# GLA gate path: gate-logit job moved later in the schedule, early release of its PSUM slot through a new semaphore, two row-sum semaphores merged into one

A Trainium2 kernel in raw Bass, reviewed for correctness before it was run.

## The reference

~~~python
import jax, jax.numpy as jnp
from jax import lax
import numpy as np
D_MODEL = 1024
BATCH = 1
SEQ = 512
DEPTH = 1
GRID_W = 64
CTX_LEN = 256
D_FF = 2816
MACARON_WEIGHT = 0.5
S5_WIDTH = 512
S5_GROUP = 16
S5_GROUPS = S5_WIDTH // S5_GROUP
S5_STATE = 64
GLA_HEADS = 4
GLA_DK = 64
GLA_DV = 128
GLA_KEY = GLA_HEADS * GLA_DK
GLA_VAL = GLA_HEADS * GLA_DV
GLA_GATE_RANK = 16
GLA_GATE_NORM = 16.0
GLA_CHUNK = 64
N_DIR = 2
N_BRANCH = 2
N_MOD = 9
RMS_EPS = 1e-6
D_IN = S5_WIDTH + 2 * GLA_KEY + 2 * GLA_VAL + N_DIR * GLA_GATE_RANK + N_BRANCH * D_MODEL
kernel_name = 'hybrid_s5_gla_macaron_dit_layer'
f32 = jnp.float32
def rms_norm(x, g):
    xf = x.astype(f32)
    y = xf * lax.rsqrt(jnp.mean(xf * xf, axis=-1, keepdims=True) + RMS_EPS)
    return (y * g.astype(f32)).astype(x.dtype)
def modulate(h, shift, scale):
    return h * (1 + scale) + shift
def swiglu(h, w_gate, w_up, w_down):
    return (jax.nn.silu(h @ w_gate) * (h @ w_up)) @ w_down
def ffn_sublayer(t, shift, scale, gate, norm_g, w_gate, w_up, w_down):
    h = modulate(rms_norm(t, norm_g), shift, scale)
    return t + gate * (MACARON_WEIGHT * swiglu(h, w_gate, w_up, w_down))
def to_col_major(t, rows):
    b, l, ch = t.shape
    return t.reshape(b, rows, GRID_W, ch).swapaxes(1, 2).reshape(b, l, ch)
def from_col_major(t, rows):
    b, l, ch = t.shape
    return t.reshape(b, GRID_W, rows, ch).swapaxes(1, 2).reshape(b, l, ch)
def _linear_recurrence(e1, e2):
    a1, b1 = e1
    a2, b2 = e2
    return a1 * a2, a2 * b1 + b2
def s5_scan(bu, lam_bar, h0):
    bu = bu.at[:, 0].add(lam_bar * h0)
    a = jnp.broadcast_to(lam_bar, bu.shape)
    _, h = lax.associative_scan(_linear_recurrence, (a, bu), axis=1)
    return h
def s5_discretise(lam_re, lam_im, log_dt, b_re, b_im):
    lam = lax.complex(jnp.minimum(lam_re.astype(f32), -1e-4), lam_im.astype(f32))
    dt = jnp.exp(log_dt.astype(f32))[:, None]
    lam_bar = jnp.exp(lam * dt)
    b = lax.complex(b_re.astype(f32), b_im.astype(f32))
    b_bar = ((lam_bar - 1.0) / lam)[..., None] * b
    return lam_bar, b_bar
def s5_branch(u_lat, u_ctx, lam_re, lam_im, log_dt, b_re, b_im, c_re, c_im, d_skip, glu_w, glu_b, need_ctx):
    def grouped(u):
        b, l, _ = u.shape
        return u.astype(f32).reshape(b, l, S5_GROUPS, S5_GROUP)
    def finish(y, u):
        b, l = u.shape[:2]
        y = y.reshape(b, l, S5_WIDTH) + d_skip.astype(f32) * u.astype(f32)
        y = jax.nn.gelu(y)
        y = y * jax.nn.sigmoid(y @ glu_w.astype(f32) + glu_b.astype(f32))
        return y.astype(u.dtype)
    bsz = u_lat.shape[0]
    ul, uc = grouped(u_lat), grouped(u_ctx)
    y_l = jnp.zeros(ul.shape, f32)
    y_c = jnp.zeros(uc.shape, f32)
    for d in range(N_DIR):
        lam_bar, b_bar = s5_discretise(lam_re[d], lam_im[d], log_dt[d], b_re[d], b_im[d])
        c_mat = lax.complex(c_re[d].astype(f32), c_im[d].astype(f32))
        bu_l = jnp.einsum('blgc,gpc->blgp', ul.astype(jnp.complex64), b_bar)
        bu_c = jnp.einsum('blgc,gpc->blgp', uc.astype(jnp.complex64), b_bar)
        if d == 1:
            bu_l, bu_c = jnp.flip(bu_l, 1), jnp.flip(bu_c, 1)
        h_c = s5_scan(bu_c, lam_bar, jnp.zeros((bsz, S5_GROUPS, S5_STATE), jnp.complex64))
        h_l = s5_scan(bu_l, lam_bar, h_c[:, -1])
        r_l = jnp.einsum('blgp,gcp->blgc', h_l, c_mat).real
        y_l = y_l + (jnp.flip(r_l, 1) if d == 1 else r_l)
        if need_ctx:
            r_c = jnp.einsum('blgp,gcp->blgc', h_c, c_mat).real
            y_c = y_c + (jnp.flip(r_c, 1) if d == 1 else r_c)
    return finish(y_l, u_lat), (finish(y_c, u_ctx) if need_ctx else None)
def gla_chunked(q, k, v, g, s0):
    bsz, nh, l, dk = q.shape
    dv = v.shape[-1]
    n = l // GLA_CHUNK
    q, k, g = [t.reshape(bsz, nh, n, GLA_CHUNK, dk) for t in (q, k, g)]
    v = v.reshape(bsz, nh, n, GLA_CHUNK, dv)
    gc = jnp.cumsum(g, axis=3)
    g_ref = gc[:, :, :, GLA_CHUNK // 2:GLA_CHUNK // 2 + 1]
    g_last = gc[:, :, :, -1:]
    scores = jnp.einsum('bhnid,bhnjd->bhnij', q * jnp.exp(gc - g_ref), k * jnp.exp(g_ref - gc))
    upto_i = jnp.tril(jnp.ones((GLA_CHUNK, GLA_CHUNK), dtype=bool))
    scores = jnp.where(upto_i, scores, 0.0)
    o_intra = jnp.einsum('bhnij,bhnje->bhnie', scores, v)
    kv = jnp.einsum('bhnjd,bhnje->bhnde', k * jnp.exp(g_last - gc), v)
    decay = jnp.exp(g_last[:, :, :, 0])
    def step(s, inp):
        dec, kv_n = inp
        return dec[..., None] * s + kv_n, s
    s_final, s_start = lax.scan(step, s0, (jnp.moveaxis(decay, 2, 0), jnp.moveaxis(kv, 2, 0)))
    s_start = jnp.moveaxis(s_start, 0, 2)
    o_inter = jnp.einsum('bhnid,bhnde->bhnie', q * jnp.exp(gc), s_start)
    return (o_intra + o_inter).reshape(bsz, nh, l, dv), s_final
def gla_branch(q_l, k_l, v_l, r_l, glr_l, q_c, k_c, v_c, r_c, glr_c, gate_up, gate_b, norm_g, need_ctx):
    def heads(t, dh):
        b, l, _ = t.shape
        return t.astype(f32).reshape(b, l, GLA_HEADS, dh).transpose(0, 2, 1, 3)
    def log_decay(glr, d):
        z = glr[..., d * GLA_GATE_RANK:(d + 1) * GLA_GATE_RANK] @ gate_up[d] + gate_b[d]
        return heads(jax.nn.log_sigmoid(z.astype(f32)) / GLA_GATE_NORM, GLA_DK)
    def readout(o, r):
        o = o.transpose(0, 2, 1, 3)
        o = o * lax.rsqrt(jnp.mean(o * o, axis=-1, keepdims=True) + RMS_EPS)
        o = o * norm_g.astype(f32).reshape(GLA_HEADS, GLA_DV)
        b, l = o.shape[:2]
        return (o.reshape(b, l, GLA_VAL) * jax.nn.silu(r.astype(f32))).astype(r.dtype)
    scale = GLA_DK ** -0.5
    lat = (heads(q_l, GLA_DK) * scale, heads(k_l, GLA_DK), heads(v_l, GLA_DV))
    cx = (heads(q_c, GLA_DK) * scale, heads(k_c, GLA_DK), heads(v_c, GLA_DV))
    bsz = q_l.shape[0]
    o_l = jnp.zeros(lat[2].shape, f32)
    o_c = jnp.zeros(cx[2].shape, f32)
    for d in range(N_DIR):
        seq_l = lat + (log_decay(glr_l, d),)
        seq_c = cx + (log_decay(glr_c, d),)
        if d == 1:
            seq_l = tuple(jnp.flip(t, 2) for t in seq_l)
            seq_c = tuple(jnp.flip(t, 2) for t in seq_c)
        oc_d, s_ctx = gla_chunked(*seq_c, jnp.zeros((bsz, GLA_HEADS, GLA_DK, GLA_DV), f32))
        ol_d, _ = gla_chunked(*seq_l, s_ctx)
        o_l = o_l + (jnp.flip(ol_d, 2) if d == 1 else ol_d)
        if need_ctx:
            o_c = o_c + (jnp.flip(oc_d, 2) if d == 1 else oc_d)
    return readout(o_l, r_l), (readout(o_c, r_c) if need_ctx else None)
def token_mixing(h_lat, h_ctx, w_in, s5_lambda_re, s5_lambda_im, s5_log_dt, s5_b_re, s5_b_im, s5_c_re, s5_c_im,
                 s5_d, s5_glu_w, s5_glu_b, s5_out, gla_gate_up, gla_gate_b, gla_norm, gla_out, w_o, rows, need_ctx):
    sizes = (S5_WIDTH, GLA_KEY, GLA_KEY, GLA_VAL, GLA_VAL, N_DIR * GLA_GATE_RANK, D_MODEL, D_MODEL)
    points = np.cumsum(sizes)[:-1].tolist()
    u_l, q_l, k_l, v_l, r_l, glr_l, ga_l, gb_l = jnp.split(h_lat @ w_in, points, axis=-1)
    u_c, q_c, k_c, v_c, r_c, glr_c, ga_c, gb_c = jnp.split(h_ctx @ w_in, points, axis=-1)
    ya_l, ya_c = s5_branch(u_l, u_c, s5_lambda_re, s5_lambda_im, s5_log_dt, s5_b_re, s5_b_im,
                           s5_c_re, s5_c_im, s5_d, s5_glu_w, s5_glu_b, need_ctx)
    q_l, k_l, v_l, r_l, glr_l = [to_col_major(t, rows) for t in (q_l, k_l, v_l, r_l, glr_l)]
    yb_l, yb_c = gla_branch(q_l, k_l, v_l, r_l, glr_l, q_c, k_c, v_c, r_c, glr_c,
                            gla_gate_up, gla_gate_b, gla_norm, need_ctx)
    yb_l = from_col_major(yb_l, rows)
    def merge(ya, yb, ga, gb):
        return (jax.nn.sigmoid(ga) * (ya @ s5_out) + jax.nn.sigmoid(gb) * (yb @ gla_out)) @ w_o
    y_ctx = merge(ya_c, yb_c, ga_c, gb_c) if need_ctx else None
    return merge(ya_l, yb_l, ga_l, gb_l), y_ctx
def setup_inputs(seed: int = 0) -> dict:
    key = jax.random.key(seed)
    ks = iter(jax.random.split(key, 40))
    def nrm(shape, scale):
        return jax.random.normal(next(ks), shape, f32) * scale
    L, D, F = DEPTH, D_MODEL, D_FF
    G, P, C = S5_GROUPS, S5_STATE, S5_GROUP
    lam_im = jnp.broadcast_to(jnp.pi * jnp.arange(P, dtype=f32), (L, N_DIR, G, P)) + nrm((L, N_DIR, G, P), 0.01)
    log_dt = jax.random.uniform(next(ks), (L, N_DIR, G), f32, float(np.log(1e-3)), float(np.log(1e-1)))
    return {
        'x': nrm((BATCH, SEQ, D), 1.0),
        'c': nrm((BATCH, D), 1.0),
        'ctx': nrm((BATCH, CTX_LEN, D), 1.0),
        'c_ctx': nrm((D,), 1.0),
        'ada_w': nrm((L, D, N_MOD * D), D ** -0.5),
        'ada_b': nrm((L, N_MOD * D), 0.02),
        'ffn1_norm': 1.0 + nrm((L, D), 0.02),
        'ffn1_w_gate': nrm((L, D, F), D ** -0.5),
        'ffn1_w_up': nrm((L, D, F), D ** -0.5),
        'ffn1_w_down': nrm((L, F, D), F ** -0.5),
        'mix_norm': 1.0 + nrm((L, D), 0.02),
        'w_in': nrm((L, D, D_IN), D ** -0.5),
        's5_lambda_re': -0.5 + nrm((L, N_DIR, G, P), 0.01),
        's5_lambda_im': lam_im,
        's5_log_dt': log_dt,
        's5_b_re': nrm((L, N_DIR, G, P, C), (2 * C) ** -0.5),
        's5_b_im': nrm((L, N_DIR, G, P, C), (2 * C) ** -0.5),
        's5_c_re': nrm((L, N_DIR, G, C, P), (2 * P) ** -0.5),
        's5_c_im': nrm((L, N_DIR, G, C, P), (2 * P) ** -0.5),
        's5_d': nrm((L, S5_WIDTH), 1.0),
        's5_glu_w': nrm((L, S5_WIDTH, S5_WIDTH), S5_WIDTH ** -0.5),
        's5_glu_b': nrm((L, S5_WIDTH), 0.02),
        's5_out': nrm((L, S5_WIDTH, D), S5_WIDTH ** -0.5),
        'gla_gate_up': nrm((L, N_DIR, GLA_GATE_RANK, GLA_KEY), GLA_GATE_RANK ** -0.5),
        'gla_gate_b': nrm((L, N_DIR, GLA_KEY), 0.1),
        'gla_norm': 1.0 + nrm((L, GLA_VAL), 0.02),
        'gla_out': nrm((L, GLA_VAL, D), GLA_VAL ** -0.5),
        'w_o': nrm((L, D, D), D ** -0.5),
        'ffn2_norm': 1.0 + nrm((L, D), 0.02),
        'ffn2_w_gate': nrm((L, D, F), D ** -0.5),
        'ffn2_w_up': nrm((L, D, F), D ** -0.5),
        'ffn2_w_down': nrm((L, F, D), F ** -0.5),
        'final_norm': 1.0 + nrm((D,), 0.02),
    }
def reference(x, c, ctx, c_ctx, ada_w, ada_b, ffn1_norm, ffn1_w_gate, ffn1_w_up, ffn1_w_down, mix_norm, w_in,
              s5_lambda_re, s5_lambda_im, s5_log_dt, s5_b_re, s5_b_im, s5_c_re, s5_c_im, s5_d, s5_glu_w, s5_glu_b,
              s5_out, gla_gate_up, gla_gate_b, gla_norm, gla_out, w_o, ffn2_norm, ffn2_w_gate, ffn2_w_up,
              ffn2_w_down, final_norm):
    rows = x.shape[1] // GRID_W
    for i in range(DEPTH):
        last = i == DEPTH - 1
        ml = jnp.split((jax.nn.silu(c) @ ada_w[i] + ada_b[i])[:, None, :], N_MOD, axis=-1)
        mc = jnp.split((jax.nn.silu(c_ctx) @ ada_w[i] + ada_b[i])[None, None, :], N_MOD, axis=-1)
        x = ffn_sublayer(x, ml[0], ml[1], ml[2], ffn1_norm[i], ffn1_w_gate[i], ffn1_w_up[i], ffn1_w_down[i])
        ctx = ffn_sublayer(ctx, mc[0], mc[1], mc[2], ffn1_norm[i], ffn1_w_gate[i], ffn1_w_up[i], ffn1_w_down[i])
        h_lat = modulate(rms_norm(x, mix_norm[i]), ml[3], ml[4])
        h_ctx = modulate(rms_norm(ctx, mix_norm[i]), mc[3], mc[4])
        y_lat, y_ctx = token_mixing(h_lat, h_ctx, w_in[i], s5_lambda_re[i], s5_lambda_im[i], s5_log_dt[i],
                                    s5_b_re[i], s5_b_im[i], s5_c_re[i], s5_c_im[i], s5_d[i], s5_glu_w[i],
                                    s5_glu_b[i], s5_out[i], gla_gate_up[i], gla_gate_b[i], gla_norm[i],
                                    gla_out[i], w_o[i], rows, not last)
        x = x + ml[5] * y_lat
        x = ffn_sublayer(x, ml[6], ml[7], ml[8], ffn2_norm[i], ffn2_w_gate[i], ffn2_w_up[i], ffn2_w_down[i])
        if not last:
            ctx = ctx + mc[5] * y_ctx
            ctx = ffn_sublayer(ctx, mc[6], mc[7], mc[8], ffn2_norm[i], ffn2_w_gate[i], ffn2_w_up[i], ffn2_w_down[i])
    return rms_norm(x, final_norm)
_drawn_inputs = setup_inputs
def setup_inputs(seed=0):
    import zlib
    import numpy as np
    out = dict(_drawn_inputs(seed))
    spreads = {}
    factors = {'ffn1_norm': 7.55,
     'mix_norm': 5.651,
     's5_lambda_re': 64.0,
     's5_lambda_im': 26.904,
     's5_log_dt': 35.312,
     's5_b_re': 37.24,
     's5_b_im': 37.472,
     's5_c_re': 38.136,
     's5_c_im': 41.208,
     's5_glu_b': 200.0,
     'gla_gate_b': 3.466,
     'gla_norm': 27.009,
     'ffn2_norm': 25.507,
     'final_norm': 19.828,
     's5_glu_w': 2.881}
    for name, (base, spread) in spreads.items():
        noise = np.random.default_rng([zlib.crc32(name.encode()), seed]).standard_normal(out[name].shape)
        drawn = base * np.exp(spread * noise) if base else spread * noise
        out[name] = __import__('jax').numpy.asarray(drawn.astype(out[name].dtype))
    for name, factor in factors.items():
        out[name] = (out[name] * factor).astype(out[name].dtype)
    return out
~~~

## The kernel before

This version passed the check below.

Parts that the change does not touch are left out, as marked.

~~~python
from contextlib import ExitStack
import math
import numpy as np
import concourse.bass as bass
from concourse import mybir
F32 = mybir.dt.float32
F32R = mybir.dt.float32r
I32 = mybir.dt.int32
ALU = mybir.AluOpType
ACT = mybir.ActivationFunctionType
AX = mybir.AxisListType
P = 128
D = 1024
KD = D // P
FF = 2816
NL, NC = 512, 256
NT = NL + NC
EPS = 1e-6
G, GC, SP5 = 32, 16, 64
W5 = G * GC
NDIR = 2
DG = NDIR * G
CH = 8
NCH = NT // CH
LCH = NL // CH
SUP = 8
HEADS, DK, DV = 4, 64, 128
KEY, VAL = HEADS * DK, HEADS * DV
RANK = 16
LC = 64
GRID_W = 64
ROWS = NL // GRID_W
C_U, C_Q, C_K, C_V, C_R, C_G = 0, 512, 768, 1024, 1536, 2048
C_GA, C_GB = 2080, 3104
SEG = 4
NSEG = FF // P // SEG
TAIL = FF // P - NSEG * SEG
SLOTS = 4
USEG = 2 * SEG + 4
FFN_UNITS = NSEG * USEG + 2 * TAIL + 4
# ... lines 41 to 68 left out
BATCHES = G // 8
# ... lines 70 to 72 left out
PAIRS = (FF // P - SEG) // 2
LAST_AHEAD = 6
LAST_ORDER = [("down", 0, e) for e in range(KD)] + [("down", 1, e) for e in range(LAST_AHEAD)] + [("sum", 0, 0)] +\
    [("down", 1, e) for e in range(LAST_AHEAD, KD)] + [("sum", 1, 0)]
LAST_BANKS = (4, 6, 2, 0)
FFN2_JOBS = SEG0_JOBS + KD * (PAIRS - 1) + len(LAST_ORDER)
HT = NL // 2
PLAIN = KD // 2
HK = KD // 2
PRODUCTS = ("p1", "p7", "p6", "p4", "p5", "p2", "p3")
NPROD = len(PRODUCTS)
RAW_BLOCK = {"p1": (0, 0), "p4": (1, 1), "p2": (0, 1)}
SUMS = ("p7", "p5", "p6", "p3")
SUMS_FOR = {"p7": 1, "p6": 4, "p5": 4, "p3": 4}
BY_DVE = ("p6", "p5")
LEAD = 5
CTX_LAG = 2
T_ORDER = (0, 1, 3, 2)
T_BANKS = (1, 1, 1, 0)
ADA_START = 2
ADA_RING0, ADA_RING = 6, 2
ADA_EARLY = 4
ADA_MIX = 7
ADA_BOTH = 5
# ... lines 97 to 100 left out
FOLDS = 2
FOLD_BLOCKS = 2 * FOLDS
FOLD_ROWS = P // FOLD_BLOCKS
# ... lines 104 to 109 left out
STRIP = 32
JOINT_FROM = 2
def row_strip(k, q):
    return STRIP * (2 * (k % 2) + q)
def ada_acc0(g):
    return 1 if g > ADA_MIX else 0
def ada_summed(nth):
    return ADA_START if nth == 0 else None if nth == 1 else ADA_START + nth - 1
UNIT, JOB = {}, {}
def _number(table, parts):
    n = 0
    for name, count in parts:
        table[name] = n
        n += count
    table["end"] = n
_number(UNIT, [("ffn1", FFN_UNITS - 2), ("q0", 1), ("q1", 1), ("glr", 1), ("k", 2), ("v", 4), ("u", 4), ("r", 4),
               ("gb", 8), ("ga", 8), ("mb", 4), ("glu", 2), ("ma", 4), ("wo", 8), ("ffn2", FFN_UNITS)])
GLA_ORDER = [("ket", 0, 1), ("sc", 0, 1), ("u", 1, 1), ("kv", 0, 2), ("u", 2, 1), ("z", 2, 1),
             ("ket", 1, 1), ("sc", 1, 1), ("u", 3, 1), ("kv", 1, 2), ("u", 4, 1), ("r", 0, 1), ("out", 1, 4), ("z", 3, 1),
             ("ket", 2, 1), ("sc", 2, 1), ("u", 5, 1), ("kv", 2, 2), ("r", 1, 1), ("u", 6, 1),
             ("ket", 3, 1), ("sc", 3, 1), ("u", 7, 1), ("kv", 3, 2), ("r", 2, 1), ("out", 3, 4)]
R_ORDER = (0, 2, 1, 3)
GLA_JOBS = sum(count for _, _, count in GLA_ORDER)
Y_JOBS = 4
Y_BUFFERS = 6
MERGE_ORDER = [("y", 0), ("y", 1), ("mb", 0), ("y", 2), ("mb", 1), ("mb", 2), ("y", 3), ("mb", 3), ("yt", 0), ("mb", 4), ("yt", 1),
               ("mb", 5), ("mb", 6), ("glu", 0), ("glu", 1), ("glu", 2), ("glu", 3), ("mb", 7)]
def y_load(h, b):
    return 2 * b + h
_number(JOB, [("vec", 1), ("x", KD), ("spread", 1), ("row1", 1), ("col1", 1), ("row0", 1), ("col0", 1), ("lam", 1), ("skip", 1),
              ("ffn1", FFN1_JOBS), ("norm1", 0), ("q0", 1), ("q1", 1), ("glr", 1), ("k", 2), ("z0", 1), ("z1", 1),
              ("v", 4), ("u0", 1), ("vt", 6), ("gla", GLA_JOBS), ("chunks", 23), ("gb", 6), ("ga", 8), ("merge", len(MERGE_ORDER)),
              ("ma", KD), ("wo", KD), ("ada7", 1), ("wo_b", 4), ("ffn2", FFN2_JOBS),
              ("end", 0)])
NADA = 9 * KD
STAGES = [("group", 0), ("group", 1)]
# ... lines 146 to 148 left out
GROUPS = 2 * PAIRS
STAGE = {key: n for n, key in enumerate(STAGES)}
# ... lines 151 to 157 left out
POOL_LOWS = [sum(not by_dve(*b) for b in BLOCKS[:n + 1]) for n in range(len(BLOCKS))]
def block_of(kind, n, i):
    return BLOCK0[STAGE[kind, n]] + i
COPY_AT, SUMS_AT = {}, {}
# ... lines 162 to 171 left out
DOWN_BANKS = [(4, 5, 6, 4, 5, 6, 0, 1)] * (PAIRS - 2) + [(0, 1, 2, 0, 1, 2, 0, 1)]
# ... lines 173 to 178 left out
OUT_BANKS = {(0, 0): 1, (0, 1): 3, (1, 0): 5, (1, 1): 7,
             (2, 0): last_bank("sum", 0), (2, 1): last_bank("down", 1, 6), (3, 0): last_bank("down", 1, 7), (3, 1): 1}
assert JOB["end"] == last_job("sum", 1) + 1
GJ = {("z", 0): JOB["z0"], ("z", 1): JOB["z1"], ("u", 0): JOB["u0"]}
MJ = {key: JOB["merge"] + n for n, key in enumerate(MERGE_ORDER)}
def _gla_jobs():
    n = JOB["gla"]
    for name, p, count in GLA_ORDER:
        GJ[(name, p)] = n
        n += count
    assert n == JOB["chunks"]
# ... lines 190 to 192 left out
CHUNK_ORDER = [("r", 1), ("xs", 6), ("gb", 1), ("xs", 6), ("gb", 1), ("ybt", 4), ("xs", 4)]
CHUNK_FIRST = {"r": 3}
CHUNK_JOBS = []
# ... lines 196 to 199 left out
CJ = {(n, b): j for n, b, j in CHUNK_JOBS}
def r_job(q):
    return GJ["r", q] if q < 3 else CJ["r", q]
def gb_job(q):
    return CJ["gb", q] if q < 2 else JOB["gb"] + q - 2
def last_user(n):
# ... lines 206 to 218 left out
    if UNIT["u"] <= n < UNIT["u"] + 4:
        return GJ["u", 2 * (n - UNIT["u"]) + 1]
    if UNIT["wo"] + 4 <= n < UNIT["wo"] + 8:
        return JOB["wo_b"] + n - UNIT["wo"] - 4
# ... lines 223 to 229 left out
TWO_PI = 2 * math.pi
# ... lines 231 to 233 left out
ROUND = 12582912.0
PI_MAX = 3.1415925
def build(nc, a, out):
    b_scr = nc.dram_tensor("b_scr", [DG, P, P], F32).ap()
    c_scr = nc.dram_tensor("c_scr", [P, DG, 9, GC], F32).ap()
    k_scr = nc.dram_tensor("k_scr", [G // 4, P, 15, GC], F32).ap()
    x_scr = nc.dram_tensor("x_scr", [P, KD, NL], F32).ap()
    u_scr = nc.dram_tensor("u_scr", [CH, GC, G, NCH], F32).ap()
    g_scr = nc.dram_tensor("g_scr", [P, 2 * KD, NL], F32).ap()
# ... lines 243 to 252 left out
    KB = 1024
# ... lines 254 to 264 left out
    ones = place("ones", [P, P], F32)
    vt = place("vt", [P, P], F32)
    mod = place("mod", [P, NADA, 2], F32)
    amul = place("amul", [P, 3, KD, 2], F32)
# ... lines 269 to 329 left out
    ke = place("ke", [P, NT], F32, at=x_at + 8 * KB)
    ket = place("ket", [P, 6, P], F32, at=x_at + 11 * KB)
    at_sb = place("at_sb", [P, 2, 4, P], F32, at=x_at + 14 * KB)
    s_cur = place("s_cur", [P, 2, 2, DV], F32, at=x_at + 22 * KB)
# ... lines 334 to 422 left out
    ps = nc.alloc_psum_tensor("ps", [P, 8, 512], F32)
# ... lines 424 to 448 left out
    def by_banks(part, f):
        return part.late and f == part.tiles - 1
    def both(j, n):
        return ps[:, 2 * (j % 4):2 * (j % 4) + 2, 0:n]
    def down_banks(j, two_banks):
        if two_banks:
            return [(both(j, 384)[:, b, :], slice(384 * b, 384 * b + 384)) for b in range(2)]
        return [(lat(j), slice(0, NL))]
    def ada_cols(j, c0=0):
# ... lines 458 to 466 left out
    ADA_COL = 384
    HALF = [slice(0, NL // 2), slice(NL // 2, NL)]
# ... lines 469 to 488 left out
    with ExitStack() as es:
        def sem(name):
            return es.enter_context(nc.semaphore(name))
# ... lines 492 to 498 left out
        GATE_IN = 2 * 16
# ... lines 500 to 511 left out
        x_here = [sem(f"x_here{t}") for t in range(6)]
        ms_ok = sem("ms_ok")
        root_ok = sem("root_ok")
        root_inv = sem("root_inv")
        shift_ok = sem("shift_ok")
        silu_c = sem("silu_c")
        cols_ok = sem("cols_ok")
        gu_ok = sem("gu_ok")
        act_hi_ok = sem("act_hi_ok")
        act_lo_ok = sem("act_lo_ok")
        gu_half_ok = sem("gu_half_ok")
        act_half_ok = sem("act_half_ok")
        sq_ok = sem("sq_ok")
        ssq_ok = sem("ssq_ok")
        rstd_ok = sem("rstd_ok")
        rows_half_ok = [sem("rows_half0"), sem("rows_half1")]
        root_half_ok = sem("root_half_ok")
        out_turned = sem("out_turned")
        rstd_half_ok = [sem("rstd_half0"), sem("rstd_half1")]
        spread_half_ok = sem("spread_half_ok")
        xgb_ok = sem("xgb_ok")
        sqb_ok = sem("sqb_ok")
        ssqb_ok = sem("ssqb_ok")
        xnb_ok = sem("xnb_ok")
        hb_hi_ok = sem("hb_hi_ok")
        hb_ok = sem("hb_ok")
        rows_done = sem("rows_done")
        spread_done = sem("spread_done")
        root_lat = sem("root_lat")
        root_ctx = sem("root_ctx")
        sqc_ok = sem("sqc_ok")
# ... lines 543 to 574 left out
        masks_ok = sem("masks_ok")
        z_a = sem("z_a")
        z_d = sem("z_d")
        e_a = sem("e_a")
# ... lines 579 to 637 left out
        SMALL = 6
# ... lines 639 to 644 left out
        def _(sp):
# ... lines 646 to 750 left out
            for q in range(4):
                for p in (2 * q, 2 * q + 1):
                    was_read(sp, GJ["u", p])
                for g in range(8):
                    dst = u_scr[:, :, 8 * q + g, :].rearrange("t c n -> c t n")
# ... lines 756 to 758 left out
            for b in range(8):
                if b == 3:
                    sp.wait_ge(u_out, G * 16)
                    is_done(sp, GJ["out", 3] + 3)
                    for q in range(4):
                        sp.dma_start(ut[:, 8 * q:8 * q + 8, :], u_scr[:, :, 8 * q:8 * q + 8, :].rearrange("t c g n -> (t c) g n"))\
# ... lines 765 to 841 left out
        def _(pool):
# ... lines 843 to 922 left out
            for k in range(KD):
                was_read(pool, last_job("down", 1, k))
                pool.tensor_scalar(xg[:, k, HALF[1]], x[:, k, HALF[1]], vt[:, 96 + k:97 + k], None, ALU.mult).then_inc(xgb_ok, 1)
        @block.tensor
        def _(pe):
# ... lines 928 to 981 left out
            def spread_roots():
# ... lines 983 to 985 left out
                for t in range(6):
                    o = both(j, 384)[:, t // 3, P * (t % 3):P * (t % 3) + P]
                    last = pe.matmul(o, root[:, t:t + 1].to_broadcast([P, P]), ident[:, :], start=True, stop=True)
                last.then_inc(job_done, 1)
# ... lines 990 to 1063 left out
            def sum_rows(o, tiles, added):
                pe.wait_ge(*added)
                for c, t in enumerate(tiles):
                    last = pe.matmul(o[:, c:c + 1], ssq[:, P * t:P * t + P], ones[:, 0:1], start=True, stop=True)
                last.then_inc(rows_done, 1)
            def spread(o, tiles, made):
                pe.wait_ge(*made)
                for c, t in enumerate(tiles):
                    last = pe.matmul(o[:, P * c:P * c + P], root[:, t:t + 1].to_broadcast([P, P]), ident[:, :], start=True, stop=True)
                last.then_inc(spread_done, 1)
            def half_rows(h, added):
                pe.wait_ge(*added)
                for t in range(2):
                    c = P * (2 * h + t)
                    last = pe.matmul(rows_half(h)[:, t:t + 1], ssq[:, c:c + P], ones[:, 0:1], start=True, stop=True)
                last.then_inc(rows_half_ok[h], 1)
            def half_spread(h):
                pe.wait_ge(rstd_half_ok[h], 1)
                for t in range(2):
                    last = pe.matmul(rstd_half(h)[:, P * t:P * t + P], root[:, 2 * h + t:2 * h + t + 1].to_broadcast([P, P]), ident[:, :],
                                     start=True, stop=True)
                last.then_inc(spread_half_ok, 1)
            def first_jobs(units, jobs):
                def part_hi(v, k, c):
                    wh, wl = wv((units + v) % 4, KD, P)
                    for r, st in enumerate((wl, wh)):
                        pe.matmul(lat(jobs + v)[:, c], st[:, k, :], h_hi[:, k, c], start=(k == 0 and r == 0), stop=False)
                def part_lo(v, k, c):
                    wh = wv((units + v) % 4, KD, P)[0]
                    last = pe.matmul(lat(jobs + v)[:, c], wh[:, k, :], h_lo[:, k, c], start=False, stop=(k == KD - 1))
                    if k == KD - 1 and c is HALF[1]:
# ... lines 1095 to 1281 left out
            def input_part(p):
                q, j = p // 2, GJ["u", p]
                n, c = UNIT["u"] + q, slice(NL, NT) if p % 2 else slice(0, NL)
                if p % 2 == 0:
# ... lines 1286 to 1350 left out
            def gate_logits(p):
                ti, d = p // 2, p % 2
                j = GJ["z", p]
                wait_read(pe, j)
                for q in range(2):
# ... lines 1356 to 1368 left out
            for t in range(6):
                j = JOB["vt"] + t
                wait_read(pe, j)
                for q in range(4):
                    last = transpose(lat(j)[:, P * q:P * q + P], v_t[:, q, P * t:P * t + P])
                last.then_inc(job_done, 1)
            def turn_keys(p):
                j = GJ["ket", p]
                pe.wait_ge(e_d, p + 1)
                wait_read(pe, j)
# ... lines 1379 to 1382 left out
            def scores(p):
                j = GJ["sc", p]
                wait_read(pe, j)
                for t in range(4):
# ... lines 1387 to 1391 left out
            def key_values(p):
                ti, d = p // 2, p % 2
                was_read(pe, GJ["ket", p])
                order = (4, 5, 0, 1, 2, 3) if d == 0 else (5, 4, 3, 2, 1, 0)
                for half in range(2):
# ... lines 1397 to 1675 left out
        def _(act):
# ... lines 1677 to 1703 left out
            is_done(act, j)
            act.activation(vt[:, :], lat(j)[:, 0:P], ACT.Copy).then_inc(slot_read[j % 4], 1)
            was_read(act, j)
            act.wait_ge(consts, 10)
            for v, row in enumerate((104, 112)):
                act.activation(cs[:, :, v], vt[:, row:row + 8], ACT.Silu)
                ins = act.activation(cs_wide[:, :, v], vt[:, row:row + 8], ACT.Silu)
            ins.then_inc(silu_c, 1)
            for t in range(3, 6):
                row_squares(t)
            act.wait_ge(ms_ok, 6)
            act.activation(root[:, :], root[:, :], ACT.Sqrt, bias=eps[:, :], scale=1.0 / D).then_inc(root_ok, 1)
            for g in (1, 0):
                j = JOB[f"row{g}"]
# ... lines 1718 to 1727 left out
            def s5_trig():
                act.wait_ge(s5_dve, 1)
                act.activation(s5t[:, 8, :], s5t[:, 4, :], ACT.Exp).then_inc(s5_act, 1)
                act.activation(s5t[:, 9, :], s5t[:, 6, :], ACT.Sin).then_inc(s5_act, 1)
                link(act.activation(s5t[:, 10, :], s5t[:, 6, :], ACT.Abs))
                act.activation(s5t[:, 11, :], s5t[:, 10, :], ACT.Sin, bias=halfpi[:, :], scale=-1.0).then_inc(s5_act, 1)
            def s5_side(i, f, j):
                act.wait_ge(b_out, i * 64 + 16 * (f + 1))
# ... lines 1736 to 1753 left out
            def last_root(h):
                j = last_job("sum", h)
                is_done(act, j)
                act.activation(root[:, 2 * h:2 * h + 2], ps[:, last_bank("sum", h), 0:2], ACT.Sqrt, bias=eps[:, :], scale=1.0 / D)\
                    .then_inc(slot_read[j % 4], 1)
            def ada_tile(g, k):
# ... lines 1760 to 1777 left out
            def ffn(jobs, parts, n, act_base, blocks_of_h=None, tile_hi=None):
                def seg(part, i):
                    js = Seg(jobs + part.jobs, part.tiles, part.side)
                    g = ADA_START + part.segs + i
                    for f in range(part.tiles):
                        jg, ju = js.gu(2 * f), js.gu(2 * f + 1)
                        dst, src = silu[:, f % 2, 0:n], lat(jg)
                        if n == NT:
                            dst, src = dst.rearrange("p (b c) -> p b c", b=2), both(jg, 384)
                        act.wait_ge(job_done, (jg + 1) + i * part.jseg)
                        act.activation(dst, src, ACT.Silu).then_inc(slot_read[jg % 4], 1)
# ... lines 1789 to 1797 left out
                        if n == NT:
                            dst, src = dst.rearrange("p (b c) -> p b c", b=2), both(ju, 384)
                        if blocks_of_h and f == SEG - 1:
                            tile_hi(1)
# ... lines 1802 to 1824 left out
            for k in range(KD):
                for c, v in ((slice(0, NL), 0), (slice(NL, NT), 1)):
                    ins = act.activation(h_hi[:, k, c], scaled[:, k, c], ACT.Identity, bias=mod[:, k, v:v + 1])
                ins.then_inc(h_hi_ok, 1)
            for g in range(4):
# ... lines 1830 to 1841 left out
            act.wait_ge(rows_done, 1)
            act.activation(root[:, 0:4], rows_lat(), ACT.Sqrt, bias=eps[:, :], scale=1.0 / D).then_inc(root_lat, 1)
            def ctx_square(k):
                was_read(act, JOB["norm1"] - KD + k)
# ... lines 1846 to 1851 left out
            for k in range(KD):
                act.wait_ge(xn_ok, KD + k + 1)
                act.activation(h_hi[:, k, 0:NL], gu[:, k % 2, 0:NL], ACT.Identity, bias=mod[:, 24 + k, 0:1])\
                    .then_inc(h_hi_ok, 1)
                if k > CTX_LAG:
# ... lines 1857 to 1859 left out
            act.wait_ge(rows_done, 2)
            act.activation(root[:, 4:6], rows_ctx(), ACT.Sqrt, bias=eps[:, :], scale=1.0 / D).then_inc(root_ctx, 1)
            def w_major(t):
                return t.rearrange("p (w r) -> p r w", r=ROWS)
# ... lines 1864 to 1873 left out
            for k in range(KD):
                act.wait_ge(xnc_ok, k + 1)
                act.activation(h_hi[:, k, NL:NT], gu[:, k % 2, NL:NT], ACT.Identity, bias=mod[:, 24 + k, 1:2])\
                    .then_inc(hc_hi_ok, 1)
            act.wait_ge(hc_ok, KD)
            j = JOB["glr"]
            is_done(act, j)
            src = lat(j)[0:64, :].rearrange("p (r w) -> p r w", w=GRID_W)
            act.activation(w_major(glr[0:64, 0:384]), src[:, :, 0:48], ACT.Copy)
            act.activation(w_major(glr[64:P, 0:P]), src[:, :, 48:64], ACT.Copy)
            act.activation(glr[64:P, P:384], ctx_(j)[0:64, 0:NC], ACT.Copy).then_inc(slot_read[j % 4], 1)
            for q in range(2):
                evac_tokens(JOB["k"] + q, kt[:, q, :], NT, P)
            def softplus(p):
                g = g_a[p % 2]
                if p >= 2:
                    act.wait_ge(e_d, p - 1)
                is_done(act, GJ["z", p])
                link(act.activation(g[:, :].rearrange("p (b c) -> p b c", b=2), both(GJ["z", p], 384), ACT.Abs,
                                    bias=vt[:, 124 + 2 * (p % 2) + p // 2:125 + 2 * (p % 2) + p // 2]))
                link(act.activation(g[:, :], g[:, :], ACT.Exp, scale=-1.0))
                act.activation(g[:, :], g[:, :], ACT.Ln, bias=ones[:, 0:1]).then_inc(z_a, 1)
            def decays(p):
                act.wait_ge(z_d, p + 1)
                gv = g_c[:, :].rearrange("p (c t) -> p c t", t=LC)
                act.activation(g_a[p % 2][:, 0:NL], g_b[:, 0:NL], ACT.Exp, scale=1.0 / 16)
                link(act.activation(decay[:, p % 2, :], gv[:, :, (LC - 1 if p % 2 == 0 else 0)], ACT.Exp, scale=1.0 / 16))
                act.activation(g_b[:, 0:NL], g_b[:, 0:NL], ACT.Exp, scale=-1.0 / 16)
                act.activation(g_d[:, :], g_d[:, :], ACT.Exp, scale=1.0 / 16)
                act.activation(g_c[:, 0:NL], g_c[:, 0:NL], ACT.Exp, scale=1.0 / 16).then_inc(e_a, 1)
            def take_v(t):
                j = JOB["vt"] + t
                is_done(act, j)
                act.activation(v_sb[:, t, :], lat(j), ACT.Copy).then_inc(slot_read[j % 4], 1)
            def take_keys(p):
                j = GJ["ket", p]
                is_done(act, j)
                act.activation(ket[:, 0:4, :].rearrange("p t c -> p (t c)"), lat(j), ACT.Copy)
                act.activation(ket[:, 4:6, :].rearrange("p t c -> p (t c)"), ctx_(j)[:, 0:2 * P], ACT.Copy)\
                    .then_inc(slot_read[j % 4], 1)
            def take_u(p):
                q, j = p // 2, GJ["u", p]
                c = slice(LCH, NCH) if p % 2 else slice(0, LCH)
                is_done(act, j)
                by_place = lat(j)[:, 0:CH * (c.stop - c.start)].rearrange("p (n t) -> p t n", t=CH)
                act.activation(u_t[:, q, :, c], by_place[:, ::-1, :], ACT.Copy).then_inc(slot_read[j % 4], 1)
            def take_out(p, parts=range(4)):
                for t in parts:
                    j = GJ["out", p] + t
                    is_done(act, j)
                    act.activation(o_sb[:, t, DV * (p - 1):DV * (p - 1) + 2 * DV].rearrange("p (b c) -> p b c", b=2),
                                   both(j, DV), ACT.Copy)\
                        .then_inc(slot_read[j % 4], 1)
                    was_read(act, j)
                    act.sem_inc(o_ok, 1)
            gates = [0]
            def take_gate(j, t):
# ... lines 1931 to 1937 left out
                was_read(act, j)
                act.dma_start(g_scr[:, t, :], buf).then_inc(gate_out[n % 2], 16)
            softplus(0)
            softplus(1)
            evac_tokens(JOB["v"], v_t[:, 0, :], NT, P)
            decays(0)
            for q in range(1, 4):
                evac_tokens(JOB["v"] + q, v_t[:, q, :], NT, P)
            decays(1)
            take_u(0)
            for t in range(6):
                take_v(t)
            take_keys(0)
            take_u(1)
            take_u(2)
            softplus(2)
            take_keys(1)
            take_u(3)
            take_u(4)
            decays(2)
            is_done(act, GJ["r", 0])
            act.wait_ge(s_ok, 2)
            act.activation(r_sb[:, 0, :], lat(GJ["r", 0]), ACT.Copy).then_inc(slot_read[GJ["r", 0] % 4], 1)
            take_out(1)
            softplus(3)
            def take_r(b):
                j = GJ["r", b]
                is_done(act, j)
                act.wait_ge(s_ok, 2 * b)
                act.activation(r_sb[:, R_ORDER[b], :], lat(j), ACT.Silu).then_inc(slot_read[j % 4], 1)
            take_keys(2)
            take_u(5)
            decays(3)
            take_r(1)
# ... lines 1972 to 1974 left out
            take_r(2)
            was_read(act, GJ["r", 0])
            act.activation(r_sb[:, 0, :], r_sb[:, 0, :], ACT.Silu)
            take_out(3)
            nctx = NC // CH
            for name, b, j in CHUNK_JOBS:
# ... lines 1981 to 1985 left out
                elif name == "r":
                    if b == 3:
                        act.wait_ge(o_rs, 1)
                        act.activation(oms[:, :], oms[:, :], ACT.Sqrt, bias=eps[:, :], scale=1.0 / DV).then_inc(o_rs, 1)
                    act.activation(r_sb[:, R_ORDER[b], :], lat(j), ACT.Silu).then_inc(slot_read[j % 4], 1)
                else:
# ... lines 1992 to 2021 left out
            for c in range(4):
                j = MJ["glu", c]
                is_done(act, j)
                act.activation(lat(j), lat(j), ACT.Sigmoid, bias=vt[:, 120 + c:121 + c]).then_inc(glu_sig, 1)
                if c:
                    gated(c - 1)
            gated(3)
            for t in range(KD):
                act.wait_ge(m32_ok, t + 1)
                act.activation(m_hi[:, t, :], lat(JOB["ma"] + t), ACT.Copy).then_inc(mh_ok, 1)
            def wo_square(k):
                was_read(act, JOB["wo"] + k)
                if k >= 1:
                    act.wait_ge(ssq_ok, KD + k - 1)
                c = slice(0, NL) if k < 4 else HALF[0]
                act.activation(silu[:, k % 2, c], x[:, k, c], ACT.Square).then_inc(sq_ok, 1)
            def wo_square_b(k):
                was_read(act, JOB["wo_b"] + k)
                if k >= 2:
                    act.wait_ge(ssqb_ok, k - 1)
                act.activation(silu[:, k % 2, HALF[1]], x[:, 4 + k, HALF[1]], ACT.Square).then_inc(sqb_ok, 1)
            def root_half(h):
                act.wait_ge(rows_half_ok[h], 1)
                act.activation(root[:, 2 * h:2 * h + 2], rows_half(h), ACT.Sqrt, bias=eps[:, :], scale=1.0 / D)\
                    .then_inc(root_half_ok, 1)
            def hi_half(h, k):
                c = HALF[h]
                act.wait_ge((xn_ok, xnb_ok)[h], (2 * KD, 0)[h] + k + 1)
                act.activation(h_hi[:, k, c], xn_tile(k), ACT.Identity, bias=mod[:, 48 + k, 0:1])\
                    .then_inc((h_hi_ok, hb_hi_ok)[h], 1)
            act.activation(oms[:, 0:1], eps[:, :], ACT.Sqrt)
            for k in range(KD):
                wo_square(k)
            root_half(0)
            act.wait_ge(cols_ok, 3)
            wo_square_b(0)
            wo_square_b(1)
            for k in range(KD):
# ... lines 2060 to 2151 left out
            for k in range(KD):
                last_square(0, k)
                act.activation(xg[:, k, HALF[0]], x[:, k, HALF[0]], ACT.Copy, scale=vt[:, 96 + k:97 + k]).then_inc(xg_ok, 1)
            for k in range(LAST_AHEAD):
                last_square(1, k)
# ... lines 2157 to 2172 left out
        def _(dve):
# ... lines 2174 to 2178 left out
            TT, TS, STT = dve.tensor_tensor, dve.tensor_scalar, dve.scalar_tensor_tensor
# ... lines 2180 to 2315 left out
            def ada_bias(cols, g):
                t, n = slice(KD * g, KD * g + KD), ada_vecs(g)
                return TT(mod[:, t, 0:n], cols[:, :, 0:n], vt[:, t].unsqueeze(2).to_broadcast([P, KD, n]), ALU.add)
            def strip_bias(j, g):
                t = slice(KD * g, KD * g + KD)
                strips = lat(j).rearrange("p (c h q r) -> p h q c r", c=4, h=2, q=2)
                o = mod[:, t, :].rearrange("p (q c) v -> p q c v", q=2)
                row = vt[:, t].rearrange("p (q c) -> p q c", q=2).unsqueeze(3).to_broadcast([P, 2, 4, 2])
                link(TT(o, strips[:, 0, :, :, 0:2], row, ALU.add))
                return TT(o, strips[:, 1, :, :, 0:2], o, ALU.add)
# ... lines 2326 to 2338 left out
            def sums_bias(cols, g):
                t = slice(KD * g, KD * g + KD)
                if ada_vecs(g) == 2:
                    for v in range(2):
                        last = TT(mod[:, t, v].rearrange("p (h t) -> p h t", h=2),
                                  cols[:, :].rearrange("p (t v h) -> p v h t", v=2, h=2)[:, v, :, :],
                                  vt[:, t].rearrange("p (h t) -> p h t", h=2), ALU.add)
                    return last
                return TT(mod[:, t, 0].rearrange("p (h t) -> p h t", h=4), cols[:, 0:KD].rearrange("p (t h) -> p h t", h=4),
                          vt[:, t].rearrange("p (h t) -> p h t", h=4), ALU.add)
            def scale_cols(q, g_row):
                n = ada_vecs(3 * q + 1)
                STT(amul[:, q, :, 0:n], mod[:, 24 * q + 8:24 * q + 16, 0:n], 1.0,
                    vt[:, g_row:g_row + 8].unsqueeze(2).to_broadcast([P, 8, n]), ALU.add, ALU.mult).then_inc(cols_ok, 1)
            def add_square(q, k, n):
                q = q - 1
# ... lines 2355 to 2562 left out
            def ffn(jobs, parts, n, q, act_base):
                def seg(part, i):
# ... lines 2565 to 2575 left out
                    for f_ in range(tiles):
# ... lines 2577 to 2588 left out
                        if n == NT:
                            hi, lo, sl = (t.rearrange("p (b c) -> p b c", b=2) for t in (hi, lo, sl))
                            up = both(ju, 384)
                        if q == 0 and ada_summed(nth) and f_ == (0 if nth else tiles - 1):
                            if is_folded(ada_summed(nth)):
# ... lines 2594 to 2738 left out
            def scaled_tile(k, j):
                for b, c, v in ((0, slice(0, 384), 0), (1, slice(384, NL), 0), (1, slice(NL, NT), 1)):
                    rs = both(j, 384)[:, b, c.start - 384 * b:c.stop - 384 * b]
                    ins = STT(scaled[:, k, c], x[:, k, c], amul[:, 0, k, v:v + 1], rs, ALU.mult, ALU.mult)
                ins.then_inc(xn_ok, 1)
            def plain_tile(k, j):
                by_bank = [t[:, k, :].rearrange("p (b c) -> p b c", b=2) for t in (scaled, x)]
                TT(by_bank[0], by_bank[1], both(j, 384), ALU.mult)
            for k in range(KD):
                j = JOB["x"] + k
                is_done(dve, j)
                dve.tensor_copy(x[:, k, :].rearrange("p (b c) -> p b c", b=2), both(j, 384)).then_inc(slot_read[j % 4], 1)
            dve.wait_ge(root_ok, 1)
            dve.reciprocal(root[:, :], root[:, :]).then_inc(root_inv, 1)
# ... lines 2753 to 2775 left out
                for c, v in ((slice(0, NL), 0), (slice(NL, NT), 1)):
                    ins = STT(h_lo[:, k, c], scaled[:, k, c], mod[:, k, v:v + 1], h_hi[:, k, c].bitcast(F32),
                              ALU.add, ALU.subtract)
                ins.then_inc(h_ok, 1)
            s5_lambda()
            for k in range(2):
                ada_add(ADA_START, k)
            s5_angle()
            ffn(JOB["ffn1"], PARTS1, NT, 0, 0)
            norm_mixer()
            def take_logits(p):
                ti, d = p // 2, p % 2
                j = GJ["z", p]
                gb_col = vt[:, 124 + 2 * d + ti:125 + 2 * d + ti]
                is_done(dve, j)
                dve.wait_ge(z_a, p + 1)
                link(TS(g_b[:, :].rearrange("p (b c) -> p b c", b=2), both(j, 384), gb_col, 0.0, ALU.add, ALU.min))
                dve.sem_inc(slot_read[j % 4], 1)
            def cumulate(p):
                d = p % 2
                link(TT(g_b[:, :], g_b[:, :], g_a[p % 2][:, :], ALU.subtract))
                step = 1 if d == 0 else -1
                link(dve.tensor_tensor_scan(g_c[:, ::step], zmask[:, :], g_b[:, ::step], 0.0, ALU.mult, ALU.add))
                gv = g_c[:, :].rearrange("p (c t) -> p c t", t=LC)
                ref, last = (LC // 2, LC - 1) if d == 0 else (LC // 2 - 1, 0)
                TT(g_b[:, 0:NL].rearrange("p (c t) -> p c t", t=LC), gv[:, 0:8, :],
                   gv[:, 0:8, ref:ref + 1].to_broadcast([P, 8, LC]), ALU.subtract)
                TT(g_d[:, :].rearrange("p (c t) -> p c t", t=LC), gv[:, :, last:last + 1].to_broadcast([P, 12, LC]),
                   gv, ALU.subtract).then_inc(z_d, 1)
            def decayed(p):
                ti, d = p // 2, p % 2
                dve.wait_ge(e_a, p + 1)
                TT(e1q[:, :], qt[:, ti, :], g_a[p % 2][:, 0:NL], ALU.mult)
                TT(kz[:, :], kt[:, ti, 0:NL], g_b[:, 0:NL], ALU.mult)
                TT(ke[:, :], kt[:, ti, :], g_d[:, :], ALU.mult).then_inc(e_d, 1)
                link(TT(qz[ti][:, d, :], qt[:, ti, :], g_c[:, 0:NL], ALU.mult))
            def masked(p):
                d, j = p % 2, GJ["sc", p]
                if d == 1:
                    both_heads = at_sb[:, :, :, :].rearrange("p h t c -> p (h t) c")
# ... lines 2816 to 2822 left out
                dve.sem_inc(slot_read[j % 4], 1)
            def states(p):
                d = p % 2
                order = (4, 5, 0, 1, 2, 3) if d == 0 else (5, 4, 3, 2, 1, 0)
                nth = 0
                prev = None
                for half in range(2):
                    j = GJ["kv", p] + half
                    is_done(dve, j)
                    for q in range(3):
                        t = order[3 * half + q]
                        for par in ((0, 1) if d == 0 else (1, 0)):
                            c = 2 * t + par
                            kv = (lat, ctx_)[par](j)[:, P * q:P * q + P]
                            if nth < 3:
                                nxt = s_cur[:, d, nth % 2, :]
# ... lines 2839 to 2843 left out
                            if nth == 0:
                                link(dve.tensor_copy(nxt, kv))
                            elif nxt is not None:
                                link(STT(nxt, prev, decay[:, p % 2, c:c + 1], kv, ALU.mult, ALU.add))
                            prev = nxt
                            nth += 1
# ... lines 2850 to 2852 left out
            dve.wait_ge(x_spilled, 16)
            for t in (tri[0:64, 0, 64:128], tri[64:128, 1, 0:64], at_sb[:, :, :, :]):
                link(dve.memset(t, 0.0))
            link(TS(twice[:, :], ident[:, :], 1.0, None, ALU.add))
            take_logits(0)
            cumulate(0)
            for j in (JOB["k"], JOB["k"] + 1, JOB["q0"], JOB["q1"]):
                was_read(dve, j)
            decayed(0)
            take_logits(1)
            cumulate(1)
            masked(0)
            decayed(1)
            states(0)
            masked(1)
            take_logits(2)
            states(1)
            cumulate(2)
            decayed(2)
            masked(2)
            take_logits(3)
            cumulate(3)
            states(2)
            decayed(3)
            masked(3)
            states(3)
            dve.wait_ge(o_ok, 8)
            ov = o_sb[:, :, :].rearrange("p t (h e) -> p (t h) e", h=HEADS)
            link(TT(osq[:, :, :], o_sb[:, :, :], o_sb[:, :, :], ALU.mult))
            dve.tensor_reduce(oms[:, :], osq[:, :, :].rearrange("p t (h e) -> p (t h) e", h=HEADS), AX.X, ALU.add)\
                .then_inc(o_rs, 1)
            link(dve.tensor_copy(lam_s[:, :, 0, :], lam8[:, :, :]))
            for n in (1, 2, 4):
                re, im = (lam_s[:, c, 0:n, :] for c in range(2))
                re_n, im_n = (lam_s[:, c, n - 1:n, :].to_broadcast([P, n, DG]) for c in range(2))
                TT(lam_t[:, 0:n, :], re, re_n, ALU.mult)
# ... lines 2889 to 3085 left out
_INS = ['x', 'c', 'ctx', 'c_ctx', 'ada_w', 'ada_b', 'ffn1_norm', 'ffn1_w_gate', 'ffn1_w_up', 'ffn1_w_down', 'mix_norm',
# ... lines 3087 to 3089 left out
def kernel(**inputs):
# ... lines 3091 to 3096 left out
    for name in _INS:
        v = _np.ascontiguousarray(inputs[name])
        arrays[f"in_{name}_dram"] = v
        args[name] = nc.dram_tensor(f"in_{name}_dram", v.shape, _mybir.dt.from_np(v.dtype), kind="ExternalInput").ap()
    out = nc.dram_tensor("out_0_dram", (1, NL, D), _mybir.dt.float32, kind="ExternalOutput").ap()
# ... lines 3102 to 3105 left out
~~~

## The change

The change shortens the gate chain of the GLA branch. The third gate-logit job moves behind the second key-value job, so that the state recurrence of the first head pair is not held up by gates needed later, and the ScalarE and VectorE programs are reordered to match. A new semaphore `z_abs` marks the end of ScalarE's only PSUM read in `softplus`, so VectorE can evacuate the logits and free the slot without waiting for Exp and Ln; the wait on `z_a` moves to `cumulate`, where the softplus result is used. The two `rows_half` semaphores become one counted semaphore, which frees the one that `z_abs` takes.

~~~diff
--- before.py
+++ after.py
@@ -123,10 +123,10 @@
         n += count
     table["end"] = n
 _number(UNIT, [("ffn1", FFN_UNITS - 2), ("q0", 1), ("q1", 1), ("glr", 1), ("k", 2), ("v", 4), ("u", 4), ("r", 4),
                ("gb", 8), ("ga", 8), ("mb", 4), ("glu", 2), ("ma", 4), ("wo", 8), ("ffn2", FFN_UNITS)])
-GLA_ORDER = [("ket", 0, 1), ("sc", 0, 1), ("u", 1, 1), ("kv", 0, 2), ("u", 2, 1), ("z", 2, 1),
-             ("ket", 1, 1), ("sc", 1, 1), ("u", 3, 1), ("kv", 1, 2), ("u", 4, 1), ("r", 0, 1), ("out", 1, 4), ("z", 3, 1),
+GLA_ORDER = [("ket", 0, 1), ("sc", 0, 1), ("u", 1, 1), ("kv", 0, 2), ("u", 2, 1),
+             ("ket", 1, 1), ("sc", 1, 1), ("u", 3, 1), ("kv", 1, 2), ("z", 2, 1), ("u", 4, 1), ("r", 0, 1), ("out", 1, 4), ("z", 3, 1),
              ("ket", 2, 1), ("sc", 2, 1), ("u", 5, 1), ("kv", 2, 2), ("r", 1, 1), ("u", 6, 1),
              ("ket", 3, 1), ("sc", 3, 1), ("u", 7, 1), ("kv", 3, 2), ("r", 2, 1), ("out", 3, 4)]
 R_ORDER = (0, 2, 1, 3)
 GLA_JOBS = sum(count for _, _, count in GLA_ORDER)
@@ -523,9 +523,10 @@
         act_half_ok = sem("act_half_ok")
         sq_ok = sem("sq_ok")
         ssq_ok = sem("ssq_ok")
         rstd_ok = sem("rstd_ok")
-        rows_half_ok = [sem("rows_half0"), sem("rows_half1")]
+        rows_half_ok = sem("rows_half_ok")
+        z_abs = sem("z_abs")
         root_half_ok = sem("root_half_ok")
         out_turned = sem("out_turned")
         rstd_half_ok = [sem("rstd_half0"), sem("rstd_half1")]
         spread_half_ok = sem("spread_half_ok")
@@ -1075,9 +1076,9 @@
                 pe.wait_ge(*added)
                 for t in range(2):
                     c = P * (2 * h + t)
                     last = pe.matmul(rows_half(h)[:, t:t + 1], ssq[:, c:c + P], ones[:, 0:1], start=True, stop=True)
-                last.then_inc(rows_half_ok[h], 1)
+                last.then_inc(rows_half_ok, 1)
             def half_spread(h):
                 pe.wait_ge(rstd_half_ok[h], 1)
                 for t in range(2):
                     last = pe.matmul(rstd_half(h)[:, P * t:P * t + P], root[:, 2 * h + t:2 * h + t + 1].to_broadcast([P, P]), ident[:, :],
@@ -1888,10 +1889,11 @@
                 g = g_a[p % 2]
                 if p >= 2:
                     act.wait_ge(e_d, p - 1)
                 is_done(act, GJ["z", p])
-                link(act.activation(g[:, :].rearrange("p (b c) -> p b c", b=2), both(GJ["z", p], 384), ACT.Abs,
-                                    bias=vt[:, 124 + 2 * (p % 2) + p // 2:125 + 2 * (p % 2) + p // 2]))
+                act.activation(g[:, :].rearrange("p (b c) -> p b c", b=2), both(GJ["z", p], 384), ACT.Abs,
+                               bias=vt[:, 124 + 2 * (p % 2) + p // 2:125 + 2 * (p % 2) + p // 2]).then_inc(z_abs, 1)
+                act.wait_ge(z_abs, p + 1)
                 link(act.activation(g[:, :], g[:, :], ACT.Exp, scale=-1.0))
                 act.activation(g[:, :], g[:, :], ACT.Ln, bias=ones[:, 0:1]).then_inc(z_a, 1)
             def decays(p):
                 act.wait_ge(z_d, p + 1)
@@ -1949,11 +1951,11 @@
                 take_v(t)
             take_keys(0)
             take_u(1)
             take_u(2)
-            softplus(2)
             take_keys(1)
             take_u(3)
+            softplus(2)
             take_u(4)
             decays(2)
             is_done(act, GJ["r", 0])
             act.wait_ge(s_ok, 2)
@@ -2040,9 +2042,9 @@
                 if k >= 2:
                     act.wait_ge(ssqb_ok, k - 1)
                 act.activation(silu[:, k % 2, HALF[1]], x[:, 4 + k, HALF[1]], ACT.Square).then_inc(sqb_ok, 1)
             def root_half(h):
-                act.wait_ge(rows_half_ok[h], 1)
+                act.wait_ge(rows_half_ok, h + 1)
                 act.activation(root[:, 2 * h:2 * h + 2], rows_half(h), ACT.Sqrt, bias=eps[:, :], scale=1.0 / D)\
                     .then_inc(root_half_ok, 1)
             def hi_half(h, k):
                 c = HALF[h]
@@ -2787,13 +2789,14 @@
                 ti, d = p // 2, p % 2
                 j = GJ["z", p]
                 gb_col = vt[:, 124 + 2 * d + ti:125 + 2 * d + ti]
                 is_done(dve, j)
-                dve.wait_ge(z_a, p + 1)
                 link(TS(g_b[:, :].rearrange("p (b c) -> p b c", b=2), both(j, 384), gb_col, 0.0, ALU.add, ALU.min))
+                dve.wait_ge(z_abs, p + 1)
                 dve.sem_inc(slot_read[j % 4], 1)
             def cumulate(p):
                 d = p % 2
+                dve.wait_ge(z_a, p + 1)
                 link(TT(g_b[:, :], g_b[:, :], g_a[p % 2][:, :], ALU.subtract))
                 step = 1 if d == 0 else -1
                 link(dve.tensor_tensor_scan(g_c[:, ::step], zmask[:, :], g_b[:, ::step], 0.0, ALU.mult, ALU.add))
                 gv = g_c[:, :].rearrange("p (c t) -> p c t", t=LC)
@@ -2864,14 +2867,14 @@
             masked(0)
             decayed(1)
             states(0)
             masked(1)
+            states(1)
             take_logits(2)
-            states(1)
             cumulate(2)
             decayed(2)
+            take_logits(3)
             masked(2)
-            take_logits(3)
             cumulate(3)
             states(2)
             decayed(3)
             masked(3)
~~~

## The check

The check is the build for the chip, then a run in the instruction-level simulator with its race detector on. The run must end, and the outputs must be finite and agree with the reference within bounds. The ways it can end:

A. it passes
B. a data race: two accesses to the same memory (SBUF, PSUM or DRAM) that nothing orders, a PSUM bank conflict among them
C. a semaphore race: a wait that different increments can meet, or an increment or clear that is not ordered with a wait and can change what the wait sees
D. deadlock or hang: instructions wait on each other for ever, whether the build finds the cycle, the simulator stops, or the run times out
E. NaN or inf turns up in an output or on the way
F. wrong values: finite, but they differ from the reference by more than the check allows
G. a read of memory that was never written or still holds another tile's data, or an access out of bounds
H. the build refuses the kernel: no space, an operand or instruction that the hardware rules do not allow, or a check of the builder such as low-precision accumulation
I. the chip stops the program with an error

## The review, before the run

**Gate-logit banks (highest risk).** Job `("z", p)` fills the two banks of `both(j, 384)`. Two engines read them. ScalarE runs `act.activation(g..., both(GJ["z", p], 384), ACT.Abs, ...)` after `is_done(act, GJ["z", p])`. VectorE runs `TS(g_b..., both(j, 384), gb_col, ...)` after `is_done(dve, j)`.

Before the change, `dve.wait_ge(z_a, p + 1)` stood ahead of that `TS`, so the Abs had finished before VectorE touched the banks. Now the first wait on ScalarE, `dve.wait_ge(z_abs, p + 1)`, comes after `link(TS(...))`. It protects the slot release but does not order the two reads.

No other path orders them. ScalarE never waits for the `TS` before the Abs: its `e_d >= p - 1` wait concerns `decayed(p - 2)`. For p = 2, ScalarE comes from `take_u(3)` and VectorE from `states(1)`, and both then wait for the same job 11. Both read all 128 partitions and the same 384 columns of each bank.

The values are safe, since neither access writes. The Trainium skill's PSUM page, however, counts ScalarE-read against VectorE-read on one bank and quadrant as a collision. A detector that tracks banks should report the pair. One that only pairs reads with writes would not.

**Slot counts.** `z2` moves from relative job 6 to 11. `ket1`, `sc1`, `u3`, `kv1` move to 6, 7, 8, 9–10. Everything from job 12 on keeps its number. Each job still increments its `slot_read` once.

**Deadlock, with the new numbers.**
- `sc1` (7) needs the slot of `kv0` half 0 (3), read in `states(0)`, which precedes `masked(1)`.
- `kv1` (9, 10) needs 5 and 6, both taken by ScalarE.
- `z2` (11) needs 7, released by `masked(1)`, before `take_logits(2)`.
- `out1` job 15 needs `z2` released: `TS` plus the third `z_abs`, and `softplus(2)` precedes `take_out(1)`.
- `z3` (18) needs 14, which `take_out(1)` reads.
- `take_logits(3)` now precedes `masked(2)`, but `sc2` (20) follows `z3` on TensorE anyway, and `softplus(3)` needs only `e_d >= 2`.

No cycle appears. TensorE's dispatch is not shown; it must follow `GLA_ORDER`.

**SBUF reuse.**
- `g_b`: `take_logits(3)` overwrites it after `decayed(2)`, which waited on `e_a` and ends in a `link`.
- `g_a`: read in `cumulate` after the moved `z_a` wait; rewritten by `softplus(p)` only after `e_d >= p - 1`.
- `ke`, `e1q`, `kz`: `decayed(3)` still follows `masked(2)`, so `ket2` and `sc2` have finished reading.
- `ket`: `ket1` (6) still follows `kv0` (3, 4), so `take_keys(1)` cannot overwrite keys in use.
- `decay`: `decays(2)` waits on `cumulate(2)`, after `states(0)`; `decays(3)` waits on `cumulate(3)`, after `states(1)`.

**Semaphores.** `z_abs` rises once per `softplus`, in order p = 0..3, on one engine. ScalarE's own `wait_ge(z_abs, p + 1)` replaces the `link` before the in-place Exp. `rows_half_ok` is raised by TensorE for h = 0 and then h = 1, and the waits are 1 and 2, the pattern `rows_done` already uses. This assumes that `half_rows(0)` is called first and that no hidden line still subscripts the old list.

**Values, shapes, initialisation.** Operands and arithmetic are unchanged, and every read is still behind its producer's job. Wrong values or NaN would need a lost ordering that was not found.

**Least trusted place.** `link(TS(... both(j, 384) ...))` in `take_logits`, now ahead of its only wait on ScalarE. The old order kept these reads apart. Waiting on `z_abs` before the `TS` would keep most of the gain. The remaining doubt is whether the detector reports two reads.

Chances: A 38%, B 52%, C 3%, D 3%, E 0.5%, F 1%, G 1%, H 1%, I 0.5%.

Forecast: B.

## The result

The version failed with a data race.

~~~text
PsumBankConflict: PSUM bank conflict (core 0): Activation READ(ps) and the earlier DVE READ(ps) both use PSUM bank 2, partitions 0-31, and nothing orders them: the earlier instruction is DVE instruction #610 and engine Activation is only synchronized with DVE instructions through #605. Two engines may not access one 2048-byte PSUM bank within the same 32-partition quadrant at the same time, reads included and whether or not their bytes overlap (here partitions 0-127 on DVE and 0-127 on Activation): the bank is one single-ported RAM per partition and the hardware does not arbitrate. On trn2 the NEFF runs to completion and NRT reports TRAINIUM_NC_ERROR_TYPE_PSUM_COLLISION (NRT_EXEC_COMPLETED_WITH_ERR, code 1004), a colliding read can return corrupted data and a colliding Activation or DVE write is mostly dropped; measured for every pairing of a PE write, an Activation read or write and a DVE read or write in one block, clean across quadrants and across banks. Order the two with a semaphore wait, or put them on different banks. (neuron-cc's scheduler fences such pairs, in a pass concourse does not run; Tile serializes the accesses to each PSUM bank.)
Prior Instruction I-13972 : DVE TensorScalarPtr wait:S[job_done]>=154 out=[dt.float32@g_b_108_set:[[768, 128], [1, 768]]] in=[dt.float32@ps_set+1024:[[4096, 128], [512, 2], [1, 384]], dt.float32@vt_57_set+124:[[128, 128], [1, 1]], 0] op0=AluOpType.add reverse0=False op1=AluOpType.min reverse1=False apply_transpose=False is_tensor_scalar_addr=False is_scalar_tensor_tensor=False is_tensor_tensor_scan=False negate_second_output=False  update:S[dve_own]++1
Current Instruction I-11381 : ACT Activation wait:S[job_done]>=154 out=[dt.float32@g_a0_106_set:[[768, 128], [1, 768]]] in=[dt.float32@ps_set+1024:[[4096, 128], [512, 2], [1, 384]], dt.float32@vt_57_set+124:[[128, 128], [1, 1]], 1, 0] func=ActivationFunctionType.Abs  update:S[z_abs]++1
~~~

## The repair

A later version passed the same check. Against the failing version:

~~~diff
--- before.py
+++ after.py
@@ -2783,21 +2783,20 @@
             for k in range(2):
                 ada_add(ADA_START, k)
             s5_angle()
             ffn(JOB["ffn1"], PARTS1, NT, 0, 0)
             norm_mixer()
             def take_logits(p):
                 ti, d = p // 2, p % 2
                 j = GJ["z", p]
                 gb_col = vt[:, 124 + 2 * d + ti:125 + 2 * d + ti]
-                is_done(dve, j)
+                dve.wait_ge(z_abs, p + 1)
                 link(TS(g_b[:, :].rearrange("p (b c) -> p b c", b=2), both(j, 384), gb_col, 0.0, ALU.add, ALU.min))
-                dve.wait_ge(z_abs, p + 1)
                 dve.sem_inc(slot_read[j % 4], 1)
             def cumulate(p):
                 d = p % 2
                 dve.wait_ge(z_a, p + 1)
                 link(TT(g_b[:, :], g_b[:, :], g_a[p % 2][:, :], ALU.subtract))
                 step = 1 if d == 0 else -1
                 link(dve.tensor_tensor_scan(g_c[:, ::step], zmask[:, :], g_b[:, ::step], 0.0, ALU.mult, ALU.add))
                 gv = g_c[:, :].rearrange("p (c t) -> p c t", t=LC)
                 ref, last = (LC // 2, LC - 1) if d == 0 else (LC // 2 - 1, 0)
~~~

## Why

The fault is in `take_logits`. In the passing version ScalarE and VectorE read the gate-logit banks one after the other. VectorE ran `dve.wait_ge(z_a, p + 1)` before its `TS`, and `z_a` is raised by the Ln that follows the Abs on ScalarE. That wait did three things: it delivered the softplus result, it kept the two PSUM reads apart, and it held the slot release until the Abs had read.

The change moved it to `cumulate`, where only the first purpose remains. Its replacement, `dve.wait_ge(z_abs, p + 1)`, stands after `link(TS(...))`. There it holds back `dve.sem_inc(slot_read[j % 4], 1)`, so TensorE cannot refill the slot too early, but it no longer orders the `TS` itself.

Both reads then start from the same event. The message shows `wait:S[job_done]>=154` on each. That is job 153, and 153 % 4 = 1, so `both(j, 384)` covers banks 2 and 3. The printed offset `ps_set+1024` agrees, since 1024 / 512 = 2. The pointer scalar is `vt_57_set+124` on both sides and the Abs writes `g_a0`, so with 124 + 2·(p % 2) + p // 2 = 124 this is p = 0. DVE instruction #610 is the `TS`, and Activation knows of DVE only through #605. Two engines therefore read bank 2 in the same quadrant with nothing between them, and the tool counts reads too.

Reading on through the other trips:
- **p = 1** is ordered by another path. `decayed(0)` waits for `e_a >= 1`. `decays(0)` raises it, and follows `softplus(1)` on ScalarE. `take_logits(1)` follows `decayed(0)` on VectorE.
- **p = 2 and p = 3** have no such path. `decays(1)` precedes `softplus(2)`, `decays(2)` precedes `softplus(3)`, and the `e_d` waits reach back only to `decayed(0)` and `decayed(1)`. The run stopped at p = 0, so these two trips are read from the code, not run.

The repair moves `dve.wait_ge(z_abs, p + 1)` in front of the `TS`. The message shows `update:S[z_abs]++1` on the Abs itself, so the wait passes only when that read is complete. This is a real ordering and not a silenced check.

Removing `is_done(dve, j)` loses nothing, because the Abs waited for `job_done` before it raised `z_abs`. The slot release still follows both reads. No cycle arises, as the passing run shows: besides ScalarE's earlier work, Abs for p waits for its job and, from p = 2, for `decayed(p - 2)`, which precedes `take_logits(p)` on VectorE.

The repair leaves the rest of the change as it was: the move of `("z", 2, 1)`, the ScalarE and VectorE reordering, the `z_a` wait in `cumulate` and the merged `rows_half_ok`. The repaired version passed with all of them, so none of them needed undoing. The `z_a` move opened the gap but is harmless once `z_abs` is waited on first.

The evidence does not settle how far the two reads would overlap in time.

## On a chip

Yes, whenever the two reads are in the same bank at the same time, which is possible because both wait for the same job. The Trainium skill's PSUM page reports that a ScalarE read and a VectorE read of one bank and quadrant raise `PSUM_COLLISION` (the run ends with status 1004) and that colliding readers mostly get wrong data. This kernel's own timing on a chip was not run.

## The review in hindsight

The forecast was right. The deciding step was noticing that the new wait "protects the slot release but does not order the two reads", together with the PSUM rule that reads against reads collide.

One statement was too broad: "No other path orders them." The trip worked out to support it was only p = 2. For p = 1 a path exists, from `softplus(1)` through `decays(0)`, `e_a` and `decayed(0)` to `take_logits(1)`. The trip that failed was p = 0, whose job the schedule change did not move. Taking all four trips through the ScalarE and VectorE call lists would have shown p = 0, 2 and 3 as open.

"The values are safe, since neither access writes" is also wrong for the chip, as the PSUM page reports wrong data for colliding reads. The 38% left on a pass rested on whether the detector pairs reads with reads; the message says that it does.

## What to carry to other kernels

When a wait is moved later to where its data is used, list everything else it ordered, including two engines that only read the same PSUM bank. Reads of one bank and quadrant by ScalarE and VectorE need an order just as writes do, and a wait placed after the read orders what follows it, not the read itself. Check each trip by itself: other semaphores may order one trip by chance and leave the others open.
